# A change to a kernel

A Trainium2 kernel in Tile. Each change is traced through the code before it is run; then its result is given, and at the end why.

## The inputs

From the reference program:

~~~python
D_MODEL = 1024
BATCH = 1
SEQ = 256
DEPTH = 2
N_EVEN = (DEPTH + 1) // 2
N_ODD = DEPTH // 2
D_FF = 2816
N_MOD = 9
EPS = 1e-6
ATT_HEADS = 4
ATT_QK_DIM = 64
ATT_V_DIM = 2 * ATT_QK_DIM
QK_COLS = ATT_HEADS * 2 * ATT_QK_DIM
ATT_WIDTH = ATT_HEADS * ATT_V_DIM
Q_BLOCK = 128
POOL_WINDOWS = (2, 4, 8, 16)
POOL_GROUPS = len(POOL_WINDOWS)
POOL_WIDTH = D_MODEL // 2
POOL_GROUP_DIM = POOL_WIDTH // POOL_GROUPS
AB_IN_WIDTH = 2 * QK_COLS + ATT_WIDTH + POOL_WIDTH
MIX_WIDTH = ATT_WIDTH + POOL_WIDTH
CONV_WIDTH = D_MODEL
CONV_K = 3
kernel_name = "hybrid_diffattn_pool_shortconv_macaron_adaln"
_drawn_inputs = setup_inputs
def setup_inputs(seed: int = 0) -> dict:
    key = jax.random.key(seed)
    ks = jax.random.split(key, 24)
    f32 = jnp.float32
    def nrm(k, shape, scale):
        return jax.random.normal(k, shape, f32) * scale
    D = D_MODEL
    return {
        "x": nrm(ks[0], (BATCH, SEQ, D), 1.0),
        "c": nrm(ks[1], (BATCH, D), 1.0),
        "norm_g": 1.0 + nrm(ks[2], (DEPTH, 3, D), 0.05),
        "w_ada": nrm(ks[3], (DEPTH, D, N_MOD * D), D ** -0.5),
        "b_ada": nrm(ks[4], (DEPTH, N_MOD * D), 0.02),
        "ffn_wg": nrm(ks[5], (DEPTH, 2, D, D_FF), D ** -0.5),
        "ffn_wu": nrm(ks[6], (DEPTH, 2, D, D_FF), D ** -0.5),
        "ffn_wd": nrm(ks[7], (DEPTH, 2, D_FF, D), D_FF ** -0.5),
        "w_in_ab": nrm(ks[8], (N_EVEN, D, AB_IN_WIDTH), D ** -0.5),
        "qk_norm_g": 1.0 + nrm(ks[9], (N_EVEN, 2, ATT_QK_DIM), 0.05),
        "lambda_q1": nrm(ks[10], (N_EVEN, ATT_QK_DIM), 0.1),
        "lambda_k1": nrm(ks[11], (N_EVEN, ATT_QK_DIM), 0.1),
        "lambda_q2": nrm(ks[12], (N_EVEN, ATT_QK_DIM), 0.1),
        "lambda_k2": nrm(ks[13], (N_EVEN, ATT_QK_DIM), 0.1),
        "subln_g": 1.0 + nrm(ks[14], (N_EVEN, ATT_V_DIM), 0.05),
        "pool_w": nrm(ks[15], (N_EVEN, POOL_GROUPS, POOL_GROUP_DIM, POOL_GROUP_DIM), POOL_GROUP_DIM ** -0.5),
        "pool_scale": 1.0 + nrm(ks[16], (N_EVEN, POOL_WIDTH), 0.1),
        "w_out_ab": nrm(ks[17], (N_EVEN, MIX_WIDTH, D), MIX_WIDTH ** -0.5),
        "w_in_c": nrm(ks[18], (N_ODD, D, 3 * CONV_WIDTH), D ** -0.5),
        "conv_w": nrm(ks[19], (N_ODD, CONV_K, CONV_WIDTH), CONV_K ** -0.5),
        "w_out_c": nrm(ks[20], (N_ODD, CONV_WIDTH, D), CONV_WIDTH ** -0.5),
    }
def setup_inputs(seed=0):
    import zlib
    import numpy as np
    out = dict(_drawn_inputs(seed))
    spreads = {}
    factors = {'qk_norm_g': 4.14, 'lambda_q1': 8.0, 'lambda_q2': 3.016, 'subln_g': 2.844}
    for name, (base, spread) in spreads.items():
        noise = np.random.default_rng([zlib.crc32(name.encode()), seed]).standard_normal(out[name].shape)
        drawn = base * np.exp(spread * noise) if base else spread * noise
        out[name] = __import__('jax').numpy.asarray(drawn.astype(out[name].dtype))
    for name, factor in factors.items():
        out[name] = (out[name] * factor).astype(out[name].dtype)
    return out
~~~

## The kernel

This version passes the check below. Parts that the changes do not touch are left out, as marked.

~~~python
import math
from contextlib import ExitStack
import concourse.bass as bass
import concourse.tile as tile
from concourse import mybir
from concourse.masks import make_identity
from concourse._compat import with_exitstack
F32 = mybir.dt.float32
F32R = mybir.dt.float32r
BF16 = mybir.dt.bfloat16
I32 = mybir.dt.int32
AF = mybir.ActivationFunctionType
ALU = mybir.AluOpType
AX = mybir.AxisListType
PSUM = bass.MemoryType.PSUM
P = 128
D = 1024
T = 256
TX = T + 2
KT = D // P
DFF = 2816
NMOD = 9
EPS = 1e-6
HEADS = 4
# ... lines 25 to 34 stand in the diff
          w_in_ab, qk_norm_g, lambda_q1, lambda_k1, lambda_q2, lambda_k2, subln_g, pool_w,
          pool_scale, w_out_ab, w_in_c, conv_w, w_out_c, out):
# ... lines 37 to 43 stand in the diff
    ps_u = ctx.enter_context(tc.tile_pool(name="ps_u", bufs=3, space=PSUM))
    ps_m = ctx.enter_context(tc.tile_pool(name="ps_m", bufs=1, space=PSUM))
    ps_a = ctx.enter_context(tc.tile_pool(name="ps_a", bufs=2, space=PSUM))
    count = [0]
    def nm(s):
        count[0] += 1
        return f"{s}_{count[0]}"
    def phase(name):
        return tc.tile_pool(name=name, bufs=1, reuse_waits="tile")
    def banks2(tag):
        t = ps_a.tile([P, 1024], F32, name=nm(tag), tag="acc")
        return [t[:, 0:512], t[:, 512:1024]]
    def bank(pool, tag):
        return pool.tile([P, 512], F32, name=nm(tag), tag=tag)
    c_sb = const.tile([P, KT], F32, name="c_sb")
    nc.sync.dma_start(out=c_sb, in_=c[0].rearrange("(p k) -> p k", k=KT))
    cact = const.tile([P, KT], F32, name="cact")
    nc.scalar.activation(out=cact, in_=c_sb, func=AF.Silu)
    ident = const.tile([P, P], F32, name="ident")
    make_identity(nc, ident)
    ones = const.tile([P, P], F32, name="ones")
    nc.gpsimd.memset(ones, 1.0)
    params = const.tile([P, 2 * P], F32, name="params")
    nb = NMOD * KT
# ... lines 68 to 85 stand in the diff
        nc.vector.tensor_tensor(out=m, in0=raw, in1=params[:, b0:b0 + KT], op=ALU.add)
# ... lines 87 to 96 stand in the diff
        for k in range(KT):
            w = adap.tile([P, D], F32, name=nm("adaw"), tag="adaw")
            nc.sync.dma_start(out=w, in_=view[:, k, i * D:(i + 1) * D])
# ... lines 100 to 117 stand in the diff
        nc.vector.scalar_tensor_tensor(out=v, in0=mods[(layer, 3 * j + 1)], scalar=1.0,
                                       in1=params[:, g0:g0 + KT], op0=ALU.add, op1=ALU.mult)
        return v
    def half(v):
# ... lines 122 to 135 stand in the diff
        lo = pool.tile([P, T], F32R, name=nm("al"), tag=f"{tag}l")
        nc.scalar.copy(hi, src)
        nc.vector.tensor_tensor(out=lo, in0=src, in1=hi.bitcast(F32), op=ALU.subtract)
        return hi, lo
    def load_raw(src, nk, ncol):
        t = rawp.tile([P, SLOT], F32, name=nm("raw"), tag="raw")
        v = t[:, 0:nk * ncol].rearrange("p (k n) -> p k n", k=nk)
        nc.sync.dma_start(out=v, in_=src.rearrange("(k p) n -> p k n", p=P))
        return v
    def mm(ps, w, xs, start, stop):
        wh, wl = w
        n = 3 * len(xs)
        i = 0
        for k, (xh, xl) in enumerate(xs):
            for a, m in ((wh, xh), (wl, xh), (wh, xl)):
# ... lines 151 to 162 stand in the diff
        t = scr.tile([P, 16], F32, name=nm("rs_t"), tag="rs_t")[:, 0:w]
        nc.vector.tensor_scalar(out=s, in0=v.bitcast(I32), scalar1=1, scalar2=None,
                                op0=ALU.logical_shift_right)
        nc.vector.tensor_scalar(out=y.bitcast(I32), in0=s, scalar1=-1.0, scalar2=float(0x5F3759DF),
                                op0=ALU.mult, op1=ALU.add)
        nc.vector.tensor_scalar(out=v, in0=v, scalar1=-0.5, scalar2=None, op0=ALU.mult)
        for _ in range(3):
            nc.vector.tensor_tensor(out=t, in0=y, in1=y, op=ALU.mult)
# ... lines 171 to 183 stand in the diff
                self.vectors(layer, j)
                self.xs = []
        def vectors(self, layer, j):
            self.gsc, self.sh = scale_vec(layer, j), mods[(layer, 3 * j)]
        def add(self, d):
            if self.n == 0:
                nc.scalar.activation(out=self.s, in_=xt[d], func=AF.Square)
# ... lines 191 to 197 stand in the diff
            hi = hp.tile([P, TX], F32R, name=nm("xh"), tag=f"g{d}h")
            lo = hp.tile([P, TX], F32R, name=nm("xl"), tag=f"g{d}l")
            g, s2 = self.gsc[:, d:d + 1], self.sh[:, d:d + 1].to_broadcast([P, 2])
            nc.scalar.copy(hi[:, T:TX], s2)
            nc.vector.tensor_tensor(out=lo[:, T:TX], in0=s2, in1=hi[:, T:TX].bitcast(F32), op=ALU.subtract)
            nc.scalar.activation(out=hi[:, 0:T], in_=xt[d], func=AF.Copy, scale=g)
            nc.vector.scalar_tensor_tensor(out=lo[:, 0:T], in0=xt[d], scalar=g, in1=hi[:, 0:T].bitcast(F32),
# ... lines 205 to 229 stand in the diff
                g, s = self.gsc[:, t:t + 1], self.sh[:, t:t + 1]
# ... lines 231 to 243 stand in the diff
    def new_acc():
        return banks2("acc") + banks2("acc")
    def region(accs, d):
        return accs[d % 4][:, (d // 4) * T:(d // 4 + 1) * T]
    def down(accs, raw, acts, first, last, gate=None, norm=None):
        for d in range(KT):
            w = split(raw[:, :, d * P:(d + 1) * P], len(acts), P)
            mm(region(accs, d), w, acts, first and d < 4, last)
            tick()
            if last:
                nc.vector.scalar_tensor_tensor(out=xt[d], in0=region(accs, d), scalar=gate[:, d:d + 1],
                                               in1=xt[d], op0=ALU.mult, op1=ALU.add)
# ... lines 256 to 303 stand in the diff
        with phase("att") as ap:
            ru = load_raw(win[:, 12 * P:16 * P], KT, 4 * P)
            qa = load_raw(win[0:4 * P, 0:8 * P], 4, D)
            qb = load_raw(win[4 * P:8 * P, 0:8 * P], 4, D)
            mask = ap.tile([P, P], BF16, name="mask")
            identb = ap.tile([P, P], BF16, name="identb")
# ... lines 310 to 312 left out
            nc.vector.tensor_copy(identb, ident)
# ... lines 314 to 320 left out
            for i, lv in enumerate((lambda_q1, lambda_k1, lambda_q2, lambda_k2)):
# ... lines 322 to 325 left out
            nc.vector.tensor_tensor(out=lp, in0=lam_in[:, 0::2, :], in1=lam_in[:, 1::2, :], op=ALU.mult)
            nc.vector.tensor_reduce(out=ls, in_=lp, axis=AX.X, op=ALU.add)
            nc.scalar.activation(out=ls, in_=ls, func=AF.Exp)
            nc.vector.tensor_tensor(out=lam, in0=ls[:, 0:1], in1=ls[:, 1:2], op=ALU.subtract)
            nc.vector.tensor_scalar(out=lam, in0=lam, scalar1=LAM_INIT, scalar2=None, op0=ALU.add)
            sgv = ap.tile([P, 1], F32, name="sgv")
            nc.vector.tensor_scalar(out=sgv, in0=params[:, SBOFF:SBOFF + 1], scalar1=1.0 - LAM_INIT,
                                    scalar2=None, op0=ALU.mult)
            us = ap.tile([P, 4, T], F32, name="us")
            for g in range(4):
                v, b = norm.raw_unit(ru[:, :, g * P:(g + 1) * P])
                nc.scalar.activation(out=us[:, g, :], in_=v, func=AF.Identity, bias=b)
                if g == 1:
                    norm.finish()
            rv = load_raw(win[:, 8 * P:12 * P], KT, 4 * P)
            hs = norm.hs
            def token_major(raws, banks):
                for u in range(4):
                    wh, wl = split(raws(u), 2, 512)
                    for kk in range(2):
                        hi, lo = hs[2 * u + kk]
                        for i in range(2):
                            ts = slice(i * P, (i + 1) * P)
                            first, last = u == 0 and kk == 0, u == 3 and kk == 1
# ... lines 350 to 355 stand in the diff
                dvs = []
                for g in range(4):
                    n, sh = 4 - g, 1 << g
                    s1 = ap.tile([P, n, T], F32, name=nm("ps"), tag=f"ps{g % 2}")
                    z = 0 if g == 0 else 1
                    nc.gpsimd.tensor_tensor(out=s1[:, :, sh:T], in0=s0[:, z:, sh:T], in1=s0[:, z:, 0:T - sh],
                                            op=ALU.add)
# ... lines 363 to 365 left out
                    nc.gpsimd.tensor_tensor(out=dv[:, 0:e], in0=s1[:, 0, 0:e], in1=rc[:, g, 0:e], op=ALU.mult)
                    nc.gpsimd.tensor_tensor(out=dv[:, 0:e], in0=dv[:, 0:e], in1=us[:, g, 0:e], op=ALU.subtract)
                    nc.vector.scalar_tensor_tensor(out=dv[:, e:T], in0=s1[:, 0, e:T], scalar=1.0 / (2 << g),
                                                   in1=us[:, g, e:T], op0=ALU.mult, op1=ALU.subtract)
                    dvs.append(dv)
                    s0 = s1
                return dvs
            def pool_out(dvs):
                for g in range(4):
                    pp = bank(ps_u, "pu")[:, 0:T]
                    nc.tensor.matmul(pp, lhsT=pw[:, g, :], rhs=dvs[g], start=True, stop=True)
                    hi = hp.tile([P, T], F32R, name=nm("ah"), tag=f"g{4 + g}h")
                    lo = hp.tile([P, T], F32R, name=nm("al"), tag=f"g{4 + g}l")
                    s = params[:, PSOFF + g:PSOFF + g + 1]
                    nc.scalar.activation(out=hi, in_=pp, func=AF.Copy, scale=s)
                    nc.vector.scalar_tensor_tensor(out=lo, in0=pp, scalar=s, in1=hi.bitcast(F32),
                                                   op0=ALU.mult, op1=ALU.subtract)
                    mix[4 + g] = (hi, lo)
            def qk_group(e):
                def raws(u):
                    r = (qa, qb)[u // 2].rearrange("p k (s n) -> p k s n", s=2)
# ... lines 387 to 392 stand in the diff
                    sq = ap.tile([P, 512], F32, name=nm("sqq"), tag="sqq", bufs=2)
                    nc.scalar.activation(out=sq, in_=banks[i], func=AF.Square)
                    nc.vector.tensor_reduce(out=ss[:, 8 * i:8 * i + 8], in_=sq.rearrange("p (a n) -> p a n", n=QK),
                                            axis=AX.X, op=ALU.add)
                y = mean_rsqrt(ss, 16, QK)
                for i in range(2):
                    qn = ap.tile([P, 512], F32, name=nm("qn"), tag="sqq", bufs=2)
                    nc.vector.tensor_tensor(out=qn.rearrange("p (a n) -> p a n", n=QK),
                                            in0=banks[i].rearrange("p (a n) -> p a n", n=QK),
                                            in1=y[:, 8 * i:8 * i + 8].unsqueeze(2).to_broadcast([P, 8, QK]),
                                            op=ALU.mult)
                    pt = bank(ps_m, "misc")
                    for b in range(4):
                        nc.tensor.transpose(out=pt[:, b * P:(b + 1) * P], in_=qn[:, b * P:(b + 1) * P], identity=ident)
                    for s in range(2):
                        nc.scalar.activation(out=qk[:, 2 * s:2 * s + 2, i * P:(i + 1) * P],
                                             in_=pt[:, s * T:(s + 1) * T].rearrange("p (b t) -> p b t", b=2),
                                             func=AF.Copy, scale=params[:, QOFF + s:QOFF + s + 1])
                return qk
            def softmax_head(qk, h):
                p = ap.tile([P, 2, 384], F32, name=nm("p"), tag="p", bufs=2)
                mx = scr.tile([P, 2, 2], F32, name=nm("mx"), tag="mx")
                sm = scr.tile([P, 2, 2], F32, name=nm("sm"), tag="sm")
                sc = ps_a.tile([P, 2, 512], F32, name=nm("sc"), tag="acc")
                for j in range(2):
                    rows = slice(j * QK, (j + 1) * QK)
# ... lines 419 to 429 left out
                for i in range(2):
                    for j in range(2):
                        nc.scalar.activation(out=p[:, j, i * P:i * P + (i + 1) * P], in_=sc[:, j, i * P:i * P + (i + 1) * P],
                                             func=AF.Exp,
                                             scale=sca, bias=mx[:, j, i:i + 1], accum_out=sm[:, j, i:i + 1])
# ... lines 435 to 437 left out
                for i in range(2):
                    seg = slice(i * P, i * P + (i + 1) * P)
                    nc.gpsimd.tensor_scalar(out=p[:, 1, seg], in0=p[:, 1, seg], scalar1=sm[:, 1, i:i + 1],
                                            scalar2=None, op0=ALU.mult)
                    nc.vector.scalar_tensor_tensor(out=w[:, seg], in0=p[:, 0, seg], scalar=sm[:, 0, i:i + 1],
                                                   in1=p[:, 1, seg], op0=ALU.mult, op1=ALU.subtract)
                return w
            def attend(e, ws, v):
                ss = scr.tile([P, 4], F32, name=nm("sso"), tag="sso")
                os_ = []
                for h in range(2):
                    hd = 2 * e + h
                    pt = bank(ps_u, "pu")
                    for b in range(3):
                        nc.tensor.transpose(out=pt[:, b * P:(b + 1) * P], in_=ws[h][:, b * P:(b + 1) * P], identity=ident)
                    wt = ap.tile([P, 384], F32, name=nm("wt"), tag="wt", bufs=2)
                    nc.scalar.copy(wt, pt[:, 0:384])
                    po = bank(ps_u, "pu")[:, 0:T]
                    hv = slice(hd * P, (hd + 1) * P)
# ... lines 457 to 462 left out
                    o = ap.tile([P, T], F32, name=nm("o"), tag="o", bufs=2)
                    nc.scalar.copy(o, po)
                    for i in range(2):
                        q = scr.tile([P, T], F32, name=nm("sq"), tag="sq")
                        nc.scalar.activation(out=q[:, 0:P], in_=o[:, i * P:(i + 1) * P], func=AF.Square,
                                             accum_out=ss[:, 2 * h + i:2 * h + i + 1])
                    os_.append(o)
                y = mean_rsqrt(ss, 4, P)
                pt = bank(ps_m, "misc")
                for h in range(2):
                    on = ap.tile([P, T], F32, name=nm("on"), tag="on", bufs=2)
                    for i in range(2):
                        ts = slice(i * P, (i + 1) * P)
                        nc.vector.tensor_scalar(out=on[:, ts], in0=os_[h][:, ts], scalar1=y[:, 2 * h + i:2 * h + i + 1],
                                                scalar2=None, op0=ALU.mult)
                        nc.tensor.transpose(out=pt[:, h * T + i * P:h * T + (i + 1) * P], in_=on[:, ts], identity=ident)
                    hi = hp.tile([P, T], F32R, name=nm("ah"), tag=f"g{2 * e + h}h")
                    lo = hp.tile([P, T], F32R, name=nm("al"), tag=f"g{2 * e + h}l")
                    nc.scalar.activation(out=hi, in_=pt[:, h * T:(h + 1) * T], func=AF.Copy, scale=sgv)
# ... lines 482 to 491 stand in the diff
            v = ap.tile([P, 2, 512], F32, name="v")
            vb = [bank(ps_u, "pu") for i in range(2)]
            token_major(lambda u: rv[:, 2 * u:2 * u + 2, :], vb)
            for i in range(2):
                nc.scalar.copy(v[:, i, :], vb[i])
            pool_out(dvs)
            attend(0, w0, v)
# ... lines 499 to 504 stand in the diff
    def conv(norm, gate, nxt):
        win = w_in_c[0]
        with phase("conv") as cp:
            keep, ys = [], []
            f0 = 0
            todo = RAW_UNITS
            for m in CONV_CHUNKS:
                r = load_raw(win[:, f0 * P:(f0 + m) * P], KT, m * P)
                for f in range(f0, f0 + m):
                    raw = r[:, :, (f - f0) * P:(f - f0 + 1) * P]
                    if f < 2 * KT:
                        k = cp.tile([P, T], F32, name=nm("kp"), tag=f"k{f}")
                        if f < RAW_UNITS:
                            v, b = norm.raw_unit(raw)
                            nc.scalar.activation(out=k, in_=v, func=AF.Identity, bias=b)
                        else:
                            nc.scalar.copy(k, unit(raw, norm.hs))
                        if f == 1:
                            norm.finish()
                        keep.append(k)
                        continue
                    t = f - 2 * KT
                    pu = unit(raw, norm.hs)
                    v = cp.tile([P, T], F32, name=nm("cv"), tag="cv", bufs=2)
                    y = cp.tile([P, T], F32, name=nm("cy"), tag="cy", bufs=2)
                    nc.vector.tensor_tensor(out=v, in0=pu, in1=keep[KT + t], op=ALU.mult)
                    cw = [params[:, COFF + j * KT + t:COFF + j * KT + t + 1] for j in range(3)]
                    nc.vector.tensor_scalar(out=y, in0=v, scalar1=cw[2], scalar2=None, op0=ALU.mult)
                    nc.vector.scalar_tensor_tensor(out=y[:, 1:T], in0=v[:, 0:T - 1], scalar=cw[1],
                                                   in1=y[:, 1:T], op0=ALU.mult, op1=ALU.add)
                    nc.vector.scalar_tensor_tensor(out=y[:, 2:T], in0=v[:, 0:T - 2], scalar=cw[0],
                                                   in1=y[:, 2:T], op0=ALU.mult, op1=ALU.add)
# ... lines 537 to 544 stand in the diff
                if h:
                    following = nxt()
                    down(accs, r, ys[4:8], False, True, gate, following)
                else:
                    down(accs, r, ys[0:4], True, False)
# ... lines 550 to 567 stand in the diff
        nc.sync.dma_start(out=rows1[0:nb, :], in_=b_ada[0].rearrange("(r q) -> r q", q=P))
        nc.sync.dma_start(out=rows1[nb:n1, :], in_=norm_g.rearrange("l j (t q) -> (l j t) q", q=P))
        nc.sync.dma_start(out=rows2[0:nb, :], in_=b_ada[1].rearrange("(r q) -> r q", q=P))
        nc.sync.dma_start(out=rows2[nb:nb + 24, :], in_=conv_w[0].rearrange("j (t q) -> (j t) q", q=P))
        nc.sync.dma_start(out=rows2[nb + 24:nb + 28, :], in_=pool_scale[0].rearrange("(t q) -> t q", q=P))
# ... lines 573 to 579 stand in the diff
        nc.scalar.copy(params[:, 0:n1], pp[:, 0:n1])
        nc.scalar.copy(params[:, P:P + n2], pp[:, P:P + n2])
        norm = Norm(0, 0, early=False)
        for t in range(KT):
            px = bank(ps_u, "pu")
            for i in range(2):
                nc.tensor.transpose(out=px[:, i * P:(i + 1) * P], in_=xr[i][:, t * P:(t + 1) * P], identity=ident)
            nc.scalar.copy(xt[t], px[:, 0:T])
            norm.add(t)
        norm.close()
        xn = []
        for t in range(KT):
# ... lines 592 to 618 stand in the diff
        def add(self, d):
            px = bank(ps_u, "pu")
            for i in range(2):
                nc.tensor.transpose(out=px[:, i * P:(i + 1) * P], in_=xt[d][:, i * P:(i + 1) * P], identity=ident)
            for i in range(2):
                nc.scalar.copy(self.ob[i][:, d * P:(d + 1) * P], px[:, i * P:(i + 1) * P])
# ... lines 625 to 630 left out
    with phase("fin") as op:
        ffn(1, 1, norm, lambda: Out(op))
_INS = ['x', 'c', 'norm_g', 'w_ada', 'b_ada', 'ffn_wg', 'ffn_wu', 'ffn_wd', 'w_in_ab', 'qk_norm_g',
# ... lines 634 to 636 left out
def kernel(**inputs):
# ... lines 638 to 644 left out
    for name in _INS:
        a = _np.ascontiguousarray(inputs[name])
        arrays[f"in_{name}_dram"] = a
        args.append(nc.dram_tensor(f"in_{name}_dram", a.shape, _mybir.dt.from_np(a.dtype), kind="ExternalInput").ap())
    for i, (shape, dtype) in enumerate(_OUTS):
        dt = _mybir.dt.from_np(_np.dtype(dtype))
        args.append(nc.dram_tensor(f"out_{i}_dram", shape, dt, kind="ExternalOutput").ap())
# ... lines 652 to 655 left out
~~~

## The check

Each version is built for the chip and then run in the instruction-level simulator with its race detector on. The run must end, and the outputs must be finite and agree with the reference within bounds. A version can fail by a data race, a semaphore race, a deadlock, NaN or inf, wrong values, a read of memory that it has not written, or a refusal by the build. The simulator fills memory that was never written with NaN and refuses most reads of bytes that still belong to an earlier tile. Tile gives a tile its slot at its first write; tiles of one tag take their slots in the order in which the code first writes them, while other ready work may be reordered; a deadlock over slots is found when the kernel is built.

## Change 1, to the kernel above

~~~diff
--- before.py
+++ after.py
@@ -25,10 +25,14 @@
 QK = 64
 LAM_INIT = 0.8 - 0.6 * math.exp(0.0)
 CHUNKS = (5, 5, 2, 5, 5)
+FIRST = (2, 5, 5, 5, 5)
+WARM = 3
+AHEAD = 3
 CONV_CHUNKS = (5, 5, 5, 3, 3, 3)
 SLOT = 5120
 POOL_EVERY = 4
 RAW_UNITS = 6
+EARLY = 1
 NEG = -1.0e30
 @with_exitstack
 def trunk(ctx: ExitStack, tc: tile.TileContext, x, c, norm_g, w_ada, b_ada, ffn_wg, ffn_wu, ffn_wd,
@@ -37,7 +41,7 @@
     nc = tc.nc
     const = ctx.enter_context(tc.tile_pool(name="const", bufs=1))
     rawp = ctx.enter_context(tc.tile_pool(name="rawp", bufs=3))
-    unitp = ctx.enter_context(tc.tile_pool(name="unitp", bufs=4))
+    unitp = ctx.enter_context(tc.tile_pool(name="unitp", bufs=5))
     hp = ctx.enter_context(tc.tile_pool(name="hp", bufs=1))
     scr = ctx.enter_context(tc.tile_pool(name="scr", bufs=2))
     adap = ctx.enter_context(tc.tile_pool(name="adap", bufs=4))
@@ -68,18 +72,24 @@
     NOFF = nb
     BOFF = (0, P)
     COFF, PSOFF, SBOFF, QOFF = P + nb, P + nb + 24, P + nb + 28, P + nb + 29
+    eps = const.tile([P, 1], F32, name="eps")
+    nc.gpsimd.memset(eps, EPS)
+    rtile = const.tile([P, TX], F32, name="rtile")
+    nc.gpsimd.memset(rtile[:, T:TX], 1.0)
     xt = [const.tile([P, T], F32, name=f"xt{t}") for t in range(KT)]
+    units = [0]
+    held = [None, 0]
+    def behind(ins):
+        if held[0] is not None and held[1] <= 0:
+            tc.add_manual_dep(ins.ins, held[0].ins.name,
+                              mybir.DependencyInfo(mybir.DependencyClass.NoSync, mybir.DependencyReason.DATA),
+                              reason="behind")
     mods = {}
-    def ada_sum(acc, width):
-        raw = const.tile([P, width // P], F32, name=nm("modr"))
-        for h in range(width // 512):
-            pt = bank(ps_m, "misc")
-            for t in range(4):
-                nc.tensor.transpose(out=pt[:, t * P:(t + 1) * P],
-                                    in_=acc[:, (4 * h + t) * P:(4 * h + t + 1) * P], identity=ident)
-            nc.vector.tensor_reduce(out=raw[:, 4 * h:4 * h + 4],
-                                    in_=pt.rearrange("p (t k) -> p t k", t=4), axis=AX.X, op=ALU.add)
-        return raw
+    def ada_sum(acc, pt, raw, h):
+        for t in range(4):
+            nc.tensor.transpose(out=pt[:, t * P:(t + 1) * P], in_=acc[:, t * P:(t + 1) * P], identity=ident)
+        nc.vector.tensor_reduce(out=raw[:, 4 * h:4 * h + 4], in_=pt.rearrange("p (t k) -> p t k", t=4),
+                                axis=AX.X, op=ALU.add)
     def ada_done(layer, i, raw):
         m = const.tile([P, KT], F32, name=nm("mod"))
         b0 = BOFF[layer] + i * KT
@@ -87,10 +97,10 @@
         mods[(layer, i)] = m
     def ada_mac(acc, w, k):
         if k == 0:
-            nc.vector.tensor_scalar(out=acc, in0=w, scalar1=cact[:, 0:1], scalar2=None, op0=ALU.mult)
+            behind(nc.vector.tensor_scalar(out=acc, in0=w, scalar1=cact[:, 0:1], scalar2=None, op0=ALU.mult))
         else:
-            nc.vector.scalar_tensor_tensor(out=acc, in0=w, scalar=cact[:, k:k + 1], in1=acc,
-                                           op0=ALU.mult, op1=ALU.add)
+            behind(nc.vector.scalar_tensor_tensor(out=acc, in0=w, scalar=cact[:, k:k + 1], in1=acc,
+                                                  op0=ALU.mult, op1=ALU.add))
     def ada_steps(layer, i):
         view = w_ada[layer].rearrange("(p k) n -> p k n", k=KT)
         acc = None
@@ -100,18 +110,25 @@
             if k == 0:
                 acc = adap.tile([P, D], F32, name=nm("acc"), tag="acc", bufs=1)
             ada_mac(acc, w, k)
-            yield
-        ada_done(layer, i, ada_sum(acc, D))
-        yield
+            yield True
+        raw = const.tile([P, KT], F32, name=nm("modr"))
+        for h in range(2):
+            ada_sum(acc[:, h * 512:(h + 1) * 512], bank(ps_m, "misc"), raw, h)
+        ada_done(layer, i, raw)
+        yield True
     background = []
-    def tick(n=1):
-        for _ in range(n):
-            while background:
-                try:
-                    next(background[0])
-                    break
-                except StopIteration:
-                    background.pop(0)
+    pace = [0.0, 0.0]
+    def tick():
+        pace[0] += pace[1]
+        while background and pace[0] >= 1.0:
+            pace[0] -= 1.0
+            if next(background[0], None) is None:
+                background.pop(0)
+                pace[0] += 1.0
+    def flush():
+        pace[0] = 1e9
+        tick()
+        pace[0] = 0.0
     def scale_vec(layer, j):
         v = const.tile([P, KT], F32, name=nm("gsc"))
         g0 = NOFF + (layer * 3 + j) * KT
@@ -122,14 +139,16 @@
         h = const.tile([P, KT], F32, name=nm("hg"))
         nc.vector.tensor_scalar(out=h, in0=v, scalar1=0.5, scalar2=None, op0=ALU.mult)
         return h
-    units = [0]
     def split(raw, a, b):
         hi = unitp.tile([P, 1024], F32R, name=nm("wh"), tag="wh")[:, 0:a * b].rearrange("p (a b) -> p a b", a=a)
         lo = unitp.tile([P, 1024], F32R, name=nm("wl"), tag="wl")[:, 0:a * b].rearrange("p (a b) -> p a b", a=a)
         nc.scalar.copy(hi, raw)
         units[0] += 1
-        eng = nc.gpsimd if POOL_EVERY and units[0] % POOL_EVERY == 0 else nc.vector
-        eng.tensor_tensor(out=lo, in0=raw, in1=hi.bitcast(F32), op=ALU.subtract)
+        if POOL_EVERY and units[0] % POOL_EVERY == 0:
+            nc.gpsimd.tensor_tensor(out=lo, in0=raw, in1=hi.bitcast(F32), op=ALU.subtract)
+        else:
+            behind(nc.vector.tensor_tensor(out=lo, in0=raw, in1=hi.bitcast(F32), op=ALU.subtract))
+        held[1] -= 1
         return hi, lo
     def split_act(pool, src, tag):
         hi = pool.tile([P, T], F32R, name=nm("ah"), tag=f"{tag}h")
@@ -151,12 +170,27 @@
                 nc.tensor.matmul(ps, lhsT=a[:, k, :], rhs=m, start=start and i == 0, stop=stop and i == n - 1,
                                  skip_group_check=True)
                 i += 1
-    def unit(raw, hs, n=T):
+    def unit(raw, hs, n=T, pu=None):
         w = split(raw, KT, P)
-        pu = bank(ps_u, "pu")[:, 0:n]
+        pu = (bank(ps_u, "pu") if pu is None else pu)[:, 0:n]
         mm(pu, w, hs, True, True)
         tick()
         return pu
+    def rsqrt_pool(v, w):
+        s = scr.tile([P, 16], I32, name=nm("rs_s"), tag="rs_t")[:, 0:w]
+        y = scr.tile([P, 16], F32, name=nm("rs_y"), tag="rs_y")[:, 0:w]
+        t = scr.tile([P, 16], F32, name=nm("rs_t"), tag="rs_t")[:, 0:w]
+        nc.vector.tensor_scalar(out=s, in0=v.bitcast(I32), scalar1=1, scalar2=None,
+                                op0=ALU.logical_shift_right)
+        nc.gpsimd.tensor_scalar(out=y.bitcast(I32), in0=s, scalar1=-1.0, scalar2=float(0x5F3759DF),
+                                op0=ALU.mult, op1=ALU.add)
+        nc.gpsimd.tensor_scalar(out=v, in0=v, scalar1=-0.5, scalar2=None, op0=ALU.mult)
+        for _ in range(3):
+            nc.gpsimd.tensor_tensor(out=t, in0=y, in1=y, op=ALU.mult)
+            nc.gpsimd.tensor_tensor(out=t, in0=t, in1=v, op=ALU.mult)
+            nc.gpsimd.tensor_scalar(out=t, in0=t, scalar1=1.5, scalar2=None, op0=ALU.add)
+            nc.gpsimd.tensor_tensor(out=y, in0=t, in1=y, op=ALU.mult)
+        return y
     def rsqrt(v, w):
         s = scr.tile([P, 16], I32, name=nm("rs_s"), tag="rs_t")[:, 0:w]
         y = scr.tile([P, 16], F32, name=nm("rs_y"), tag="rs_y")[:, 0:w]
@@ -171,13 +205,17 @@
             nc.vector.tensor_tensor(out=t, in0=t, in1=v, op=ALU.mult)
             nc.vector.scalar_tensor_tensor(out=y, in0=t, scalar=1.5, in1=y, op0=ALU.add, op1=ALU.mult)
         return y
-    def mean_rsqrt(src, w, n):
+    def mean_rsqrt(src, w, n, pool=False):
         v = scr.tile([P, 16], F32, name=nm("var"), tag="var")[:, 0:w]
+        if pool:
+            nc.scalar.activation(out=v, in_=src, func=AF.Identity, scale=1.0 / n, bias=eps)
+            return rsqrt_pool(v, w)
         nc.vector.tensor_scalar(out=v, in0=src, scalar1=1.0 / n, scalar2=EPS, op0=ALU.mult, op1=ALU.add)
         return rsqrt(v, w)
     class Norm:
         def __init__(self, layer, j, early=True):
             self.s = scr.tile([P, T], F32, name=nm("ssum"), tag="ssum", bufs=1)
+            self.free, self.used, self.ahead = [], 0, 1
             self.n = 0
             self.early = early
             if early:
@@ -191,7 +229,8 @@
             else:
                 q = scr.tile([P, T], F32, name=nm("sq"), tag="sq")
                 nc.scalar.activation(out=q, in_=xt[d], func=AF.Square)
-                nc.vector.tensor_tensor(out=self.s, in0=self.s, in1=q, op=ALU.add)
+                eng = nc.vector if self.early else nc.gpsimd
+                eng.tensor_tensor(out=self.s, in0=self.s, in1=q, op=ALU.add)
             self.n += 1
             if not self.early:
                 return
@@ -205,25 +244,33 @@
                                            op0=ALU.mult, op1=ALU.subtract)
             self.xs.append((hi, lo))
         def close(self):
+            with tc.high_priority():
+                self.rms()
+        def rms(self):
             pr = bank(ps_m, "misc")
             for i in range(2):
                 nc.tensor.matmul(pr[:, i:i + 1], lhsT=self.s[:, i * P:(i + 1) * P], rhs=ones[:, 0:1],
                                  start=True, stop=True, skip_group_check=True)
-            y = mean_rsqrt(pr[:, 0:2], 2, D)
+            y = mean_rsqrt(pr[:, 0:2], 2, D, not self.early)
+            eng = nc.vector if self.early else nc.gpsimd
             pb = bank(ps_m, "misc")
             for i in range(2):
                 yb = scr.tile([P, P], F32, name=nm("yb"), tag="yb")
-                nc.vector.tensor_scalar(out=yb, in0=ones, scalar1=y[:, i:i + 1], scalar2=None, op0=ALU.mult)
+                last = eng.tensor_scalar(out=yb, in0=ones, scalar1=y[:, i:i + 1], scalar2=None, op0=ALU.mult)
                 nc.tensor.matmul(pb[:, i * P:(i + 1) * P], lhsT=yb, rhs=ident, start=True, stop=True,
                                  skip_group_check=True)
-            self.r = scr.tile([P, TX], F32, name=nm("r"), tag="r", bufs=1)
-            nc.vector.memset(self.r[:, T:TX], 1.0)
-            nc.vector.tensor_copy(self.r[:, 0:T], pb[:, 0:T])
+            if self.early:
+                held[:] = [last, AHEAD]
+            self.r = rtile
+            (nc.vector.tensor_copy if self.early else nc.scalar.copy)(self.r[:, 0:T], pb[:, 0:T])
         def times_r(self, t):
             a = scr.tile([P, T], F32, name=nm("nx"), tag="nx", bufs=2)
             nc.gpsimd.tensor_tensor(out=a, in0=xt[t], in1=self.r[:, 0:T], op=ALU.mult)
             return a
         def finish(self, a=None):
+            with tc.high_priority():
+                self.products(a)
+        def products(self, a):
             hs = []
             for t in range(KT):
                 at = a[t] if a else self.times_r(t)
@@ -231,13 +278,18 @@
                 hi = hp.tile([P, T], F32R, name=nm("ah"), tag=f"h{t}h")
                 lo = hp.tile([P, T], F32R, name=nm("al"), tag=f"h{t}l")
                 h = scr.tile([P, T], F32, name=nm("nh"), tag="nh")
-                nc.vector.tensor_scalar(out=h, in0=at, scalar1=g, scalar2=s, op0=ALU.mult, op1=ALU.add)
-                nc.scalar.copy(hi, h)
+                eng = nc.gpsimd if t % 2 else nc.vector
+                eng.tensor_scalar(out=h, in0=at, scalar1=g, scalar2=s, op0=ALU.mult, op1=ALU.add)
+                nc.scalar.activation(out=hi, in_=at, func=AF.Identity, scale=g, bias=s)
                 nc.vector.tensor_tensor(out=lo, in0=h, in1=hi.bitcast(F32), op=ALU.subtract)
                 hs.append((hi, lo))
             self.hs = hs
         def raw_unit(self, raw):
-            pu = unit(raw, self.xs, TX)
+            if not self.free and self.used >= 3 and self.ahead > 0:
+                self.free = banks2("pa")
+                self.ahead -= 1
+            pu = unit(raw, self.xs, TX, self.free.pop(0) if self.free and self.used >= 3 else None)
+            self.used += 1
             t = scr.tile([P, TX], F32, name=nm("tx"), tag="tx", bufs=2)
             nc.vector.tensor_tensor(out=t, in0=pu, in1=self.r, op=ALU.mult)
             return t[:, 0:T], t[:, T:T + 1]
@@ -256,48 +308,60 @@
                 norm.add(d)
         if last:
             norm.close()
-    def ffn(layer, j, norm, nxt):
+    def ffn(layer, j, norm, nxt, chunks=CHUNKS, rg0=None):
         with phase(nm("ffn")) as fp:
-            accs = new_acc()
-            f0 = 0
             todo = [RAW_UNITS if norm.early else 0]
-            for ci, n in enumerate(CHUNKS):
+            starts = [sum(chunks[:i]) for i in range(len(chunks))]
+            loads, sgs = {}, {}
+            wg, wu, wd = ffn_wg[layer, j], ffn_wu[layer, j], ffn_wd[layer, j]
+            def load(ci):
+                n, f0 = chunks[ci], starts[ci]
                 cols = slice(f0 * P, (f0 + n) * P)
-                rg = load_raw(ffn_wg[layer, j][:, cols], KT, n * P)
-                ru = load_raw(ffn_wu[layer, j][:, cols], KT, n * P)
-                rd = load_raw(ffn_wd[layer, j][cols, :], n, D)
-                sg, acts = [], []
-                for f in range(n):
-                    raw = rg[:, :, f * P:(f + 1) * P]
-                    s = fp.tile([P, T], F32, name=nm("sg"), tag=f"sg{f}")
-                    if todo[0]:
-                        todo[0] -= 1
-                        v, b = norm.raw_unit(raw)
-                        nc.scalar.activation(out=s, in_=v, func=AF.Silu, bias=b)
-                    else:
-                        nc.scalar.activation(out=s, in_=unit(raw, norm.hs), func=AF.Silu)
-                    if norm.early and ci == 0 and f == 1:
-                        norm.finish()
-                    sg.append(s)
-                for f in range(n):
-                    raw = ru[:, :, f * P:(f + 1) * P]
-                    if todo[0]:
-                        todo[0] -= 1
-                        v, b = norm.raw_unit(raw)
-                        nc.vector.scalar_tensor_tensor(out=sg[f], in0=v, scalar=b, in1=sg[f],
-                                                       op0=ALU.add, op1=ALU.mult)
-                    else:
-                        nc.vector.tensor_tensor(out=sg[f], in0=unit(raw, norm.hs), in1=sg[f], op=ALU.mult)
-                    acts.append(split_act(fp, sg[f], f"a{f}"))
-                last = ci == len(CHUNKS) - 1
+                g = rg0 if ci == 0 and rg0 is not None else load_raw(wg[:, cols], KT, n * P)
+                loads[ci] = (g, load_raw(wu[:, cols], KT, n * P), load_raw(wd[cols, :], n, D))
+            def gate_unit(ci, f):
+                raw = loads[ci][0][:, :, f * P:(f + 1) * P]
+                s = fp.tile([P, T], F32, name=nm("sg"), tag=f"sg{f}")
+                if todo[0]:
+                    todo[0] -= 1
+                    v, b = norm.raw_unit(raw)
+                    nc.scalar.activation(out=s, in_=v, func=AF.Silu, bias=b)
+                else:
+                    nc.scalar.activation(out=s, in_=unit(raw, norm.hs), func=AF.Silu)
+                sgs[ci, f] = s
+                if norm.early and ci == 0 and f == 1:
+                    norm.finish()
+            def up_unit(ci, f):
+                raw = loads[ci][1][:, :, f * P:(f + 1) * P]
+                s = sgs[ci, f]
+                if todo[0]:
+                    todo[0] -= 1
+                    v, b = norm.raw_unit(raw)
+                    nc.vector.scalar_tensor_tensor(out=s, in0=v, scalar=b, in1=s, op0=ALU.add, op1=ALU.mult)
+                else:
+                    nc.vector.tensor_tensor(out=s, in0=unit(raw, norm.hs), in1=s, op=ALU.mult)
+                return split_act(fp, s, f"a{f}")
+            load(0)
+            early = 0
+            accs = None
+            for ci, n in enumerate(chunks):
+                last = ci == len(chunks) - 1
+                for f in range(early, n):
+                    gate_unit(ci, f)
+                acts = [up_unit(ci, f) for f in range(n)]
+                early = 0
+                if not last:
+                    load(ci + 1)
+                    for early in range(1, EARLY + 1):
+                        gate_unit(ci + 1, early - 1)
+                if accs is None:
+                    accs = new_acc()
                 if last:
-                    while background:
-                        tick()
+                    flush()
                     gate, following = half(mods[(layer, 2 + 6 * j)]), nxt()
-                    down(accs, rd, acts, False, True, gate, following)
+                    down(accs, loads[ci][2], acts, False, True, gate, following)
                 else:
-                    down(accs, rd, acts, ci == 0, False)
-                f0 += n
+                    down(accs, loads[ci][2], acts, ci == 0, False)
         return following
     def attention(norm, gate, nxt):
         win = w_in_ab[0]
@@ -350,6 +414,7 @@
                             nc.tensor.matmul(banks[i], lhsT=hi[:, ts], rhs=wh[:, kk, :], start=first, stop=False)
                             nc.tensor.matmul(banks[i], lhsT=hi[:, ts], rhs=wl[:, kk, :], start=False, stop=False)
                             nc.tensor.matmul(banks[i], lhsT=lo[:, ts], rhs=wh[:, kk, :], start=False, stop=last)
+                    tick()
             mix = [None] * 8
             def pool_sums():
                 s0 = us
@@ -387,6 +452,8 @@
                     return r[:, 2 * (u % 2):2 * (u % 2) + 2, :, e * 2 * P:(e + 1) * 2 * P]
                 banks = banks2("qk")
                 token_major(raws, banks)
+                return banks
+            def qk_norm(e, banks):
                 qk = ap.tile([P, 4, T], F32, name=nm("qk"), tag=f"qk{e}")
                 ss = scr.tile([P, 16], F32, name=nm("ss"), tag="ss")
                 for i in range(2):
@@ -482,10 +549,11 @@
                     nc.vector.scalar_tensor_tensor(out=lo, in0=pt[:, h * T:(h + 1) * T], scalar=sgv,
                                                    in1=hi.bitcast(F32), op0=ALU.mult, op1=ALU.subtract)
                     mix[2 * e + h] = (hi, lo)
-            qk0 = qk_group(0)
+            b0, b1 = qk_group(0), qk_group(1)
             dvs = pool_sums()
+            qk0 = qk_norm(0, b0)
             w0 = [softmax_head(qk0, 0), softmax_head(qk0, 1)]
-            qk1 = qk_group(1)
+            qk1 = qk_norm(1, b1)
             ro = load_raw(w_out_ab[0][4 * P:8 * P, :], 4, D)
             ro2 = load_raw(w_out_ab[0][0:4 * P, :], 4, D)
             w1 = [softmax_head(qk1, 0), softmax_head(qk1, 1)]
@@ -499,6 +567,7 @@
             attend(1, w1, v)
             accs = new_acc()
             down(accs, ro, mix[4:8], True, False)
+            flush()
             following = nxt()
             down(accs, ro2, mix[0:4], False, True, gate, following)
         return following
@@ -537,8 +606,7 @@
                     nc.vector.tensor_tensor(out=y, in0=y, in1=keep[t], op=ALU.mult)
                     ys.append(split_act(hp, y, f"g{t}"))
                 f0 += m
-            while background:
-                tick()
+            flush()
             accs = new_acc()
             for h in range(2):
                 r = load_raw(w_out_c[0][4 * h * P:(4 * h + 4) * P, :], 4, D)
@@ -550,18 +618,19 @@
         return following
     with phase("start") as sp:
         view = w_ada[0].rearrange("(p k) n -> p k n", k=KT)
-        def load_ada(u):
+        wa = []
+        def load_ada(k, n):
             t = rawp.tile([P, SLOT], F32, name=nm("raw"), tag="raw")
-            v = t[:, 0:4 * D].rearrange("p (k n) -> p k n", k=2)
-            nc.sync.dma_start(out=v, in_=view[:, 2 * u:2 * u + 2, 0:2 * D])
-            return v
-        wa = [load_ada(0)]
+            v = t[:, 0:2 * n * D].rearrange("p (k n) -> p k n", k=n)
+            nc.sync.dma_start(out=v, in_=view[:, k:k + n, 0:2 * D])
+            wa.extend([v[:, j, 0:D], v[:, j, D:2 * D]] for j in range(n))
+        load_ada(0, 2)
         xr = []
         for i in range(2):
             xx = sp.tile([P, D], F32, name=nm("xin"))
             nc.sync.dma_start(out=xx, in_=x[0, i * P:(i + 1) * P, :])
             xr.append(xx)
-        wa.append(load_ada(1))
+        load_ada(2, 2)
         n1, n2 = nb + 6 * KT, nb + 31
         rows1 = sp.tile([P, P], F32, name="rows1")
         rows2 = sp.tile([P, P], F32, name="rows2")
@@ -573,7 +642,14 @@
         nc.sync.dma_start(out=rows2[nb + 28:nb + 29, :], in_=subln_g)
         for h in range(2):
             nc.sync.dma_start(out=rows2[nb + 29:nb + 31, h * QK:(h + 1) * QK], in_=qk_norm_g[0])
-        wa += [load_ada(2), load_ada(3)]
+        load_ada(4, 2)
+        for k in (6, 7):
+            wa.append([])
+            for i in range(2):
+                w = adap.tile([P, D], F32, name=nm("adaw"), tag="adaw")
+                nc.sync.dma_start(out=w, in_=view[:, k, i * D:(i + 1) * D])
+                wa[k].append(w)
+        rg0 = load_raw(ffn_wg[0, 0][:, 0:FIRST[0] * P], KT, FIRST[0] * P)
         pp = bank(ps_m, "misc")
         nc.tensor.transpose(out=pp[:, 0:n1], in_=rows1[0:n1, :], identity=ident[0:n1, 0:n1])
         nc.tensor.transpose(out=pp[:, P:P + n2], in_=rows2[0:n2, :], identity=ident[0:n2, 0:n2])
@@ -592,27 +668,39 @@
             a = sp.tile([P, T], F32, name=nm("xn"))
             nc.gpsimd.tensor_tensor(out=a, in0=xt[t], in1=norm.r[:, 0:T], op=ALU.mult)
             xn.append(a)
-        acc = sp.tile([P, 2 * D], F32, name="acc0")
-        for u in range(4):
-            for k in range(2):
-                ada_mac(acc, wa[u][:, k, :], 2 * u + k)
-        raw = ada_sum(acc, 2 * D)
-        for i in range(2):
-            ada_done(0, i, raw[:, i * KT:(i + 1) * KT])
-        norm.vectors(0, 0)
+        with tc.high_priority():
+            acc = [sp.tile([P, D], F32, name=f"acc0{i}") for i in range(2)]
+            raw = [const.tile([P, KT], F32, name=nm("modr")) for i in range(2)]
+            for k in range(KT - 1):
+                for i in (1, 0):
+                    ada_mac(acc[i], wa[k][i], k)
+            wu = banks2("warm")
+            for n in range(WARM):
+                nc.tensor.matmul(wu[1], lhsT=wa[5][0][:, 0:P], rhs=wa[5][0][:, 0:512], start=True, stop=True)
+            for i in (1, 0):
+                pts = banks2("acc")
+                for h in range(2):
+                    seg = slice(h * 512, (h + 1) * 512)
+                    ada_mac(acc[i][:, seg], wa[KT - 1][i][:, seg], KT - 1)
+                    ada_sum(acc[i][:, seg], pts[h], raw[i], h)
+                ada_done(0, i, raw[i])
+            norm.vectors(0, 0)
         norm.finish(xn)
-    def schedule(layer, ids):
+    def schedule(layer, ids, ticks):
         background.extend(ada_steps(layer, i) for i in ids)
-    schedule(0, (2, 3, 4, 5, 6, 7))
-    norm = ffn(0, 0, norm, lambda: Norm(0, 1))
+        pace[0], pace[1] = 0.0, 9.0 * len(background) / ticks
+    schedule(0, (2, 3, 4, 5), 70)
+    norm = ffn(0, 0, norm, lambda: Norm(0, 1), FIRST, rg0)
+    schedule(0, (6, 7), 20)
     norm = attention(norm, mods[(0, 5)], lambda: Norm(0, 2))
-    schedule(0, (8,))
-    schedule(1, (0, 1, 2, 3))
+    schedule(0, (8,), 70)
+    schedule(1, (0, 1, 2), 70)
     norm = ffn(0, 1, norm, lambda: Norm(1, 0))
-    schedule(1, (4, 5, 6, 7))
+    schedule(1, (3, 4, 5), 70)
     norm = ffn(1, 0, norm, lambda: Norm(1, 1))
-    schedule(1, (8,))
+    schedule(1, (6, 7), 22)
     norm = conv(norm, mods[(1, 5)], lambda: Norm(1, 2))
+    schedule(1, (8,), 40)
     class Out:
         def __init__(self, pool):
             self.ob = [pool.tile([P, D], F32, name=nm("ob")) for i in range(2)]
~~~

### Trace

1. Hunks in order.
   - Constants FIRST, WARM, AHEAD, EARLY. `unitp` goes to 5 buffers.
   - `eps` and `rtile` join `const`; `behind` adds NoSync edges.
   - `ada_sum` takes its bank from the caller; `ada_steps`, `tick` and `flush` are paced.
   - `split` uses `behind`; `unit` accepts a bank; `rsqrt_pool` runs on GpSimd after a first shift on Vector.
   - `Norm` takes `free`/`used`/`ahead`, high priority, and `rtile` instead of tag `r`.
   - `products` divides work over three engines; `raw_unit` borrows from tag `acc` of `ps_a`.
   - `ffn` prefetches one chunk and one gate unit.
   - Attention runs both `qk_group` calls before `qk_norm`; conv uses `flush`.
   - Start: two weights of k=6,7 go to `adaw`, `rg0` is loaded early, warm matmuls are added. The schedule of `mods` changes.

2. SBUF space. Tags `wh` and `wl` hold 1024 F32, 4096 B each, so the fifth buffer adds 8192 B. `r` (1032 B) leaves `scr` and `rtile` (1032 B) enters `const`. Long-lived pools afterwards: `rawp` 61440, `unitp` 40960, `hp` 16×1032+16×1024=32896, `adap` 20480, `scr` about 11000, `const` about 12000: about 178800 B. Printed attention tiles, without the small `sgv`: masks 512, us 4096, ps0/ps1 7168, qk 8192, sqq 4096, p 6144, wt 3072, o and on 4096, v 4096: 41472 B. That is about 220000 B, and even the passing version's printed part plus the unprinted `w` exceeds 208 KiB (212992 B). The Trainium skill's SBUF page gives 224 KiB active (229376 B) and about 208 KiB after DMA scratch. The passing build must therefore hold less scratch than that or share space in a way not shown. The allocations of `w`, `dv`, `pw` and the lambda tiles are left out, so the total cannot be formed. This remains an open risk of a build refusal.

3. PSUM. `ps_u` 3 banks, `ps_m` 1, `ps_a` 2×2: eight, unchanged. `raw_unit` counts: used=0,1,2 take `pu`; used=3 finds `free` empty and `ahead`=1, takes `banks2("pa")`, pops bank 0; used=4 pops bank 1; used=5 takes `pu` again. Does "pa" block on the old accumulators? These are read by `scalar_tensor_tensor(out=xt[d], in0=region(accs, d)...` earlier in code, none of which needs "pa". `new_acc()` now comes after the raw units, and an unwritten accumulator holds no slot across them.

4. Attention slots. The fourth raw unit uses one bank of a pa tile and releases it after the `tx` product. `b0, b1 = qk_group(0), qk_group(1)` then hold both `acc` slots. `qk_norm(0, b0)` frees b0; the first `sc` takes it; the second `sc` needs a slot while b1 lives. It gets the first `sc`'s slot after its four Exp reads, from the free pool. Even if it had to await b1, `qk_norm(1, b1)` reads only b1 and does not depend on that `sc`. There is no cycle. The tick inside `token_major` puts transposes in bank "misc", not in the open groups' banks.

5. Raw-weight slots at the start. Three `load_ada` calls fill the three slots; `rg0` is the fourth and waits for the first, freed by the k=0,1 `ada_mac` calls that come later. Do those need anything behind `rg0`? Their operands are the first DMA, `cact` and `acc`; k=6,7 sit in four `adaw` tiles loaded before `rg0`. The earlier version had the same fourth-load pattern and nothing in the macs needs the blocked load.

6. Ffn loop. FIRST sums to 22 and CHUNKS to 22, times 128 is 2816. First trip: gates f=0,1, ups, `load(1)`, gate_unit(1,0), then `new_acc`, `down`. The third load of chunk 1 awaits `rd` of chunk 0, released in `down(0)`; `down` needs old `rd`, `acts` and accumulators, not that load. Tile may issue other ready DMAs such as `adaw` meanwhile. gate_unit(1,0) writes tag `sg0`, whose old tile was last read in `split_act` of up f=0, already done. Middle trip: `range(1, 5)` skips the gate made early. Last trip makes no load.

7. Modulations. An id takes eight yields plus one: 9, matching `9.0 * len(background)`. `next(..., None) is None` pops an exhausted generator and refunds its step. Needs: ffn(0,0) gate 2 and Norm(0,1) ids 3,4, with 5 passed to attention: scheduled (2,3,4,5) and flushed. Attention needs 6,7 for Norm(0,2): `flush()` precedes `nxt()`. Then 8 with (1,0..2); (1,3..5); (1,6,7) flushed in conv; (1,8) flushed in ffn(1,1). Every key exists before use.

8. `behind`. `held` is set only under `if self.early`, when `eng` is Vector, and every `behind` call is a Vector instruction, so a NoSync edge lies on one in-order queue. The held `last` depends on `rms`, whose inputs are all earlier in code than any instruction held behind it. The edge follows code order, so it closes no loop with data edges. The argument order (later instruction first) cannot be confirmed from the documented names alone.

9. `rtile`. Columns T:TX are written once by the GpSimd memset; 0:T by each `rms`. Could a later norm overwrite r while the older norm reads? The reads in `raw_unit` and `times_r` come earlier in code, and Tile tracks that write-after-read on a single tile.

10. GpSimd operands. `mean_rsqrt(..., pool=True)` reads PSUM `pr` with ScalarE, bias `eps` written by memset; afterwards `v`, `s`, `y`, `t` are all SBUF. `yb` comes from `ones` and `y`; `pb` is copied by `nc.scalar.copy`. No GpSimd instruction touches PSUM, which the Trainium skill's PSUM page forbids. The seed's integer conversion in fp32 plus three Newton steps loses nothing that matters.

11. Start arithmetic. For k=0..6 both `acc` tiles are built in full; k=7 is added by 512-column halves, each transposed and reduced into `raw[:, 4 * h:4 * h + 4]`. The warm matmul reads loaded `wa[5][0]`, writes `wu[1]`, 512 F32 in a single bank, and nobody reads it. In `products`, `hi` and `h` apply the same affine; `lo` is `h` minus the stored `hi`, so a rounding difference is absorbed.

12. Weighing. No ordering, value or unwritten-read fault was found. The riskiest new access is `sc` beside b1 in `ps_a`, closed because `qk_norm(1, b1)` waits on no `sc`. What stays open is the 8 KiB in `unitp`, met at build if it does not fit. A pass is forecast, with a space refusal the main alternative.

Verdict before the run: it passes the check (chance of passing: 70 in 100).

### Result

The version was refused by the build.

~~~text
ValueError: Not enough space for pool "att" with 54.34375 kb per partition, max_allocated=0 in MemoryType.SB. There was 47.03125 kb per partition left
  Pool allocated at kernel.py:368
  line 741, in kernel: trunk(tc, *args)
~~~

## Trying a fix

Step 2 named this risk. Pool "att" asks for 54.34375 kb, 47.03125 kb remain: 7.3125 kb short. The fifth `unitp` buffer costs 8 kb (`wh` plus `wl`, 4 kb each). Returning to `bufs=4` leaves 55.03125 kb; no printed code holds five splits at once.

~~~diff
--- before.py
+++ after.py
@@ -42,5 +42,5 @@
     const = ctx.enter_context(tc.tile_pool(name="const", bufs=1))
     rawp = ctx.enter_context(tc.tile_pool(name="rawp", bufs=3))
-    unitp = ctx.enter_context(tc.tile_pool(name="unitp", bufs=5))
+    unitp = ctx.enter_context(tc.tile_pool(name="unitp", bufs=4))
     hp = ctx.enter_context(tc.tile_pool(name="hp", bufs=1))
     scr = ctx.enter_context(tc.tile_pool(name="scr", bufs=2))
~~~

The space left becomes 55.03125 kb against 54.34375 kb, a margin of 0.6875 kb. The other printed phases are smaller than "att". Each `split` is consumed by the products that follow it, so four buffers close no slot loop. The refusal came before scheduling finished, so a second fault may still show: slot order in `acc`, a `behind` edge, or a race. Those traced clean, which favours a pass. Chance of passing: 82 in 100.

The patched version passed the check.

The run confirms that the patched version builds and passes the check; it was not run on a chip. The patch cures the fault for the check, since the space exists again. It gives up the fifth `unitp` buffer, the room to prepare one more weight split ahead, and keeps the rest of the change. Single buffers for tags `sqq`, `wt`, `p` and `on` would free 7680 B in "att", also enough by count, but no run tested that.

## Why change 1 failed

The rule comes from the message: a pool must fit in what is left when it is allocated. `unitp` stays open for the whole kernel, so its buffers are gone when `with phase("att") as ap:` asks for space. No printed hunk of change 1 adds a tile to `ap`. Before the change, the four buffers of `unitp` left room for this pool.

On a chip. The build refuses this version, so no program exists and nothing reaches a chip.

The trace in hindsight. Step 2 found the place, computed 8192 B correctly, then stopped at "the total cannot be formed"; step 12 forecast a pass over it. The printed uses allowed a useful estimate. `w0` and `w1` are all made before `attend(0, w0, v)`, so four `w` tiles live together; `ws[h][:, b * P:(b + 1) * P]` over three blocks makes each likely 384 wide, 6144 B in all if F32. `pool_sums` likely keeps four `dv` of width `T`, 4096 B, and `pw[:, g, :]` suggests 2048 B.

Those 12288 B added to the step's 41472 B give 53760 B, near the message's 55648 B. With the step's 178800 B the sum is 232560 B, above even the full 229376 B. The two small-pool figures were approximate, but the estimate pointed to refusal.

The step's excuse, that the passing version also seemed too large against 208 KiB, showed only that the usable limit was higher. It said nothing of the margin.

To carry over. When a long-lived pool gains a buffer, sum that buffer's bytes over every tag in the pool whose tiles give no `bufs=` of their own, then total all pools that are open together with the largest phase pool, inferring unprinted tiles from their slices and from how many are live together. If that estimate exceeds the SBUF page's active 224 KiB, forecast a refusal.
